# A change to a kernel

A Trainium2 kernel in Tile. Each change is traced through the code before it is run; then its result is given, and at the end why.

## The inputs

From the reference program:

~~~python
D_MODEL = 1024
BATCH = 1
SEQ = 1024
DEPTH = 1
DEC_BATCH = 8
DEC_SEQ = 16
PAST_LEN = 128
CHUNK = 64
MIX_WIDTH = D_MODEL
HEAD_DIM = 64
RWKV_WIDTH = MIX_WIDTH // 2
RWKV_HEADS = RWKV_WIDTH // HEAD_DIM
ATT_WIDTH = MIX_WIDTH - RWKV_WIDTH
ATT_HEADS = ATT_WIDTH // HEAD_DIM
DECAY_LORA = 64
ICLR_LORA = 64
GATE_LORA = 128
RWKV_COLS = 3 * RWKV_WIDTH + DECAY_LORA + ICLR_LORA + GATE_LORA
RWKV_SPLITS = [RWKV_WIDTH, 2 * RWKV_WIDTH, 3 * RWKV_WIDTH,
               3 * RWKV_WIDTH + DECAY_LORA, 3 * RWKV_WIDTH + DECAY_LORA + ICLR_LORA]
ATT_COLS = 3 * ATT_WIDTH
IN_COLS = RWKV_COLS + ATT_COLS
LEFT_CHUNKS = 8
ATT_WINDOW = LEFT_CHUNKS * CHUNK
BAND = ATT_WINDOW + CHUNK
REL_MAX = 128
N_REL = 2 * REL_MAX + 1
D_FF = 2816
NORM_EPS = 1e-5
GN_EPS = 64e-5
NEG_INF = -1e30
kernel_name = "rwkv7_chunkband_hymba_macaron_step"
_first_inputs = setup_inputs
_narrow_inputs = setup_inputs
~~~

The reference program's inputs, by name, type and shape:

~~~text
x_prompt: float32 [1, 1024, 1024]
x_sample: float32 [8, 16, 1024]
state_shift: float32 [1, 8, 1792]
state_wkv: float32 [1, 8, 8, 64, 64]
cache_attn_k: float32 [1, 8, 8, 128, 64]
cache_attn_v: float32 [1, 8, 8, 128, 64]
norm_ff1: float32 [1, 1024]
w_ff1_gate: float32 [1, 1024, 2816]
w_ff1_up: float32 [1, 1024, 2816]
w_ff1_down: float32 [1, 2816, 1024]
norm_mix: float32 [1, 1024]
w_in: float32 [1, 1024, 3328]
mu_shift: float32 [1, 1792]
w0: float32 [1, 512]
w_lora_up: float32 [1, 64, 512]
a0: float32 [1, 512]
a_lora_up: float32 [1, 64, 512]
g_lora_up: float32 [1, 128, 512]
k_k: float32 [1, 512]
k_a: float32 [1, 512]
r_k: float32 [1, 8, 64]
ln_x_w: float32 [1, 512]
ln_x_b: float32 [1, 512]
rel_bias: float32 [1, 8, 257]
w_out: float32 [1, 1024, 1024]
norm_ff2: float32 [1, 1024]
w_ff2_gate: float32 [1, 1024, 2816]
w_ff2_up: float32 [1, 1024, 2816]
w_ff2_down: float32 [1, 2816, 1024]
norm_final: float32 [1024]
~~~

## The kernel

This version passes the check below. Parts that the changes do not touch are left out, as marked.

~~~python
import math
from contextlib import ExitStack
import concourse.bass as bass
import concourse.tile as tile
from concourse import mybir
from concourse.masks import make_identity
from concourse._compat import with_exitstack
F32 = mybir.dt.float32
F32R = mybir.dt.float32r
AF = mybir.ActivationFunctionType
ALU = mybir.AluOpType
AX = mybir.AxisListType
PSUM = bass.MemoryType.PSUM
P = 128
DM = 1024
KC = DM // P
NPT = 8
NT = 9
T = NT * P
TG = 384
DFF = 2816
NF = DFF // P
NB, NQ = 8, 16
HD = 64
NPAIR = 4
NH = 2 * NPAIR
NRC = 14
L = 32
NG = 5
NCK = 8 * NG
SPAN = 1 + 1024 + NB * (NQ + 1)
DECAY = math.exp(-0.5)
NEG = -1e30
V_FF1, V_MIX, V_FF2, V_MU, V_W0, V_A0, V_KK, V_KA, V_LW, V_LB, V_RK, V_N = (
    0, 8, 16, 24, 38, 42, 46, 50, 54, 58, 62, 66)
class _K:
    pass
def _flat(t):
    return t.rearrange("p c l -> p (c l)")
PARTS = ((0, 320), (640, 256))
HEAD_ORDER = (0, 2, 4, 6, 1, 3, 5, 7)
HEADS = (slice(0, HD), slice(HD, P))
QK = [(p, kind) for p in range(NPAIR) for kind in range(2)]
NQK = 8
def _bank(k, name):
    return k.psum.tile([P, 512], F32, tag=k.ptag, bufs=k.pbufs, name=name)
def _constants(k, a):
    nc = k.nc
    c = k.const
    def t(shape, name):
        return c.tile(shape, F32, tag=name, name=name)
    k.ident = t([P, P], "ident")
    make_identity(nc, k.ident)
    k.mhalf = t([P, 8], "mhalf")
    nc.gpsimd.memset(k.mhalf, -0.5)
    k.vec = t([P, V_N], "vec")
def _vectors(k, parts, queue):
    nc = k.nc
    r, n = parts[0][0], sum(x[1] for x in parts)
    rows = k.h.tile([n, P], F32, tag="vrows", bufs=1, name="vrows")
    for r0, m, ap in parts:
        queue.dma_start(rows[r0 - r:r0 - r + m, :], ap.rearrange("(c p) -> c p", p=P))
    ps = _bank(k, "ps_v")
    nc.tensor.transpose(ps[:, :n], rows, k.ident[:n, :n])
    nc.vector.tensor_copy(k.vec[:, r:r + n], ps[:, :n])
def _more_vectors(k, a):
    nc = k.nc
    def t(shape, name):
        return k.const.tile(shape, F32, tag=name, name=name)
# ... lines 70 to 80 left out
def _bias_tables(k, a):
# ... lines 82 to 84 left out
    room = k.xgp.tile([P, KC * TG], F32, tag="xg", bufs=6, name="room")
    tab = room[:8, 0:257]
    nc.scalar.dma_start(tab, a["rel_bias"][0])
    ext = room[:8, 384:768]
    nc.gpsimd.memset(ext, 0.0)
    nc.vector.tensor_scalar(ext[:, 127:384], tab, tab[:, 0:1], None, ALU.subtract)
    extd = k.tc.dram_tile([8, 384], F32, name="ext_d")
    nc.scalar.dma_start(extd, ext)
    k.maskb = room[:, 768:768 + P].rearrange("p (b q) -> p b q", q=NQ)
    nc.gpsimd.memset(k.maskb, 0.0)
    for step, base in ((-1, 0), (1, NQ - 1)):
# ... lines 96 to 98 left out
    for p in range(NPAIR):
        yield
        buf = k.xgp.tile([P, KC * TG], F32, tag="xg", bufs=6, name="bias")
# ... lines 102 to 122 left out
def _split(k, dst, raw):
    k.nc.scalar.activation(dst[:, 0], raw, AF.Copy)
    k.nc.gpsimd.tensor_tensor(dst[:, 1], raw, dst[:, 0].bitcast(F32), ALU.subtract)
def _load_w(k, src, shape, rearr, **kw):
    raw = k.w.tile([P, k.raww], F32, tag="raw", bufs=k.nraw, name="raw")[:, :DM]
    if len(shape) == 2:
        raw = raw.rearrange("p (a b) -> p a b", b=shape[1])
    k.wq.dma_start(raw, src.rearrange(rearr, **kw) if rearr else src)
    pool, nspl = k.spl
    d = pool.tile([P, 2] + shape, F32R, tag="spl", bufs=nspl, name="spl")
    _split(k, d, raw)
    return d
def _cols(k, w, f0):
    return _load_w(k, w[:, f0:f0 + P], [KC, P], "(c p) f -> p c f", p=P)
def _rms(k, x, junk):
    nc = k.nc
    ss = k.sm.tile([P, 1], F32, tag="ss", name="ss")
    rs = k.sm.tile([P, 1], F32, tag="rs", name="rs")
    nc.scalar.activation(junk, x, AF.Square, accum_out=ss)
    nc.vector.tensor_scalar(rs, ss, 1.0 / DM, 1e-5, ALU.mult, ALU.add)
    nc.gpsimd.tensor_tensor(ss, rs, k.mhalf[:, 0:1], ALU.pow)
    return ss
def _xg_tile(k):
    return k.xgp.tile([P, KC, TG], F32R, tag="xg", bufs=6, name="xg")
def _norm_t(k, v0, rooms):
    nc = k.nc
    for g in range(3):
        xns = []
        for i in range(3 * g, 3 * g + 3):
            xn = next(rooms)
            rs = _rms(k, k.x[i], xn)
            nc.vector.tensor_scalar(xn, k.x[i], rs, None, ALU.mult)
            xns.append(xn)
        yield
        hi, lo = _xg_tile(k), _xg_tile(k)
        for c in range(KC):
            ps = _bank(k, "ps_n")
            for j in range(3):
                nc.tensor.transpose(ps[:, j * P:(j + 1) * P], xns[j][:, c * P:(c + 1) * P], k.ident)
            gain = k.vec[:, v0 + c:v0 + c + 1]
            nc.scalar.activation(hi[:, c], ps[:, :TG], AF.Copy, scale=gain)
            nc.vector.scalar_tensor_tensor(
                lo[:, c], ps[:, :TG], gain, hi[:, c].bitcast(F32), ALU.mult, ALU.subtract)
        k.xg.append((hi, lo))
        yield
def _mm_cols(k, ps, w, g):
    while len(k.xg) <= g:
        next(k.norm)
    hi, lo = k.xg[g]
    mm = k.nc.tensor.matmul
    for c in range(KC):
        mm(ps, w[:, 0, c], hi[:, c], start=c == 0, stop=False)
        mm(ps, w[:, 0, c], lo[:, c], start=False, stop=False)
        mm(ps, w[:, 1, c], hi[:, c], start=False, stop=c == KC - 1)
def _x_forms(k, part, xns):
    nc = k.nc
    o, n = PARTS[part]
    FX, FT = k.F[part]
    def turned(c, half):
        ps = k.turn(part, c)
        t = o + half * n
        end = t + n
        while t < end:
            i, r = divmod(t, P)
            m = min(P - r, end - t)
            at = t - o - half * n
            nc.tensor.transpose(ps[:, at:at + m], xns[i - o // P][r:r + m, c * P:c * P + P],
                                k.ident[r:r + m, r:r + m])
            t += m
        return ps[:, :n]
    for c in range(4):
        buf = k.bsp.tile([P, k.bsw], F32, tag=k.bst, bufs=k.nbs, name="bs")
        bs = buf[:, :4 * n].rearrange("p (j n) -> p j n", n=n)
        x11, x12, x21, x22 = [turned(cc, half) for cc, half in ((c, 0), (c, 1), (c + 4, 0), (c + 4, 1))]
        for j, ps in enumerate((x11, x21, x22)):
            nc.scalar.activation(FX[:, 0, j, c], ps, AF.Copy)
            nc.vector.tensor_tensor(FX[:, 1, j, c], ps, FX[:, 0, j, c].bitcast(F32), ALU.subtract)
        sub = lambda out, x, y: nc.vector.tensor_tensor(bs[:, out], x, y, ALU.subtract)
        nc.scalar.activation(bs[:, 2], x12, AF.Copy)
        sub(0, bs[:, 2], x11)
        sub(1, x22, bs[:, 0])
        sub(2, x22, bs[:, 2])
        sub(3, x21, bs[:, 1])
        nc.scalar.activation(FT[:, 0, :, c], bs, AF.Copy)
        hi = FT[:, 0, :, c].bitcast(F32)
        nc.vector.tensor_tensor(FT[:, 1, 0, c], bs[:, 0], hi[:, 0], ALU.subtract)
        nc.gpsimd.tensor_tensor(FT[:, 1, 1:4, c], bs[:, 1:4], hi[:, 1:4], ALU.subtract)
        yield
def _form_tile(pool, part, forms):
    return pool.tile([P, 2, forms, 4, PARTS[part][1]], F32R, tag=f"F{forms}", bufs=1, name="F")
def _w_forms(k, src):
    nc = k.nc
    raw = k.w.tile([P, KC, 2 * P], F32, tag="raw", bufs=2, name="raw")
    nc.sync.dma_start(raw, src.rearrange("(c p) f -> p c f", p=P))
    a11, a12 = raw[:, 0:4, 0:P], raw[:, 4:8, 0:P]
    a21, a22 = raw[:, 0:4, P:2 * P], raw[:, 4:8, P:2 * P]
    def form(x):
        d = k.w.tile([P, 2, 4, P], F32R, tag="frm", bufs=7, name="frm")
        nc.scalar.activation(d[:, 0], x, AF.Copy)
        nc.gpsimd.tensor_tensor(d[:, 1], x, d[:, 0].bitcast(F32), ALU.subtract)
        return d
    def comb(x, y, op):
        d = k.w.tile([P, 4, P], F32, tag="cmb", bufs=3, name="cmb")
        nc.vector.tensor_tensor(d, x, y, op)
        return d
    yield form(a11), 0, "a"
    s1 = comb(a21, a22, ALU.add)
    yield form(s1), 3, "c"
    s2 = comb(s1, a11, ALU.subtract)
    yield form(s2), 4, "a"
    yield form(a12), 1, "b"
    yield form(comb(a11, a21, ALU.subtract)), 5, "a"
    yield form(comb(a12, s2, ALU.subtract)), 2, "c"
    yield form(a22), 6, "a"
def _gate_up(k, wg, wu, hd, m, between=None, gates=None, lead=()):
    nc = k.nc
    hs = [k.hx.tile([P, 2, 2, n], F32, tag=f"hs{p}", bufs=1, name="hs") for p, (o, n) in enumerate(PARTS)]
    for up, w in enumerate((wg, wu)):
        source = gates if gates and not up else _w_forms(k, w[:, 2 * m * P:2 * m * P + 2 * P])
        forms = list(lead) if m == 0 and not up else list(source)
        state = [{}, {}]
        turns = [(t, p) for t in range(7) for p in range(2)]
        if m == 0 or (up and m == NF // 2 - 1):
            turns = [(t, p) for p in range(2) for t in range(7)]
        if m == 0 and not up:
            turns = [(t, p) for p in range(2) for t in range(k.lead)]
            turns += [(t, p) for t in range(k.lead, 7) for p in range(2)]
        for t, p in turns:
            if m == 0 and not up and (t, p) == (0, 1):
                between()
            if t == len(forms):
                forms.append(next(source))
            frm, j, bank = forms[t]
            n = PARTS[p][1]
            st = state[p]
            new = bank not in st
            if new:
                tag = "a" if bank == "a" else "bc"
                st[bank] = k.psum.tile([P, 512], F32, tag=f"{tag}{p}", bufs=2, name="pa" if bank == "a" else "pb")[:, :n]
            ps = st[bank]
            F, jj = (k.F[p][0], j) if j < 3 else (k.F[p][1], j - 3)
            for c in range(4):
                kw = dict(skip_group_check=True)
                nc.tensor.matmul(ps, frm[:, 0, c], F[:, 0, jj, c], start=new and c == 0, stop=False, **kw)
                nc.tensor.matmul(ps, frm[:, 0, c], F[:, 1, jj, c], start=False, stop=False, **kw)
                nc.tensor.matmul(ps, frm[:, 1, c], F[:, 0, jj, c], start=False, stop=c == 3, **kw)
            scale = 0.5 if up else 1.0
            def keep(name):
                r = k.w.tile([P, 320], F32, tag="r", bufs=4, name="r")[:, :n]
                nc.scalar.activation(r, ps, AF.Copy, scale=scale)
                st[name] = r
            def whole(r, f, half):
                h = hs[p][:, f, half]
                y = k.hx.tile([P, k.ny], F32, tag="y", bufs=k.nyb, name="y")[:, :n]
                nc.vector.scalar_tensor_tensor(y, ps, scale, st[r], ALU.mult, ALU.add)
                if up:
                    nc.gpsimd.tensor_tensor(h, h, y, ALU.mult)
                else:
                    nc.scalar.activation(h, y, AF.Silu)
            if t == 0:
                keep("m1")
            elif t == 1:
                keep("m5")
            elif t == 2:
                keep("u2")
            elif t == 3:
                whole("m1", 0, 0)
            elif t == 4:
                whole("m5", 1, 1)
            elif t == 5:
                whole("u2", 0, 1)
            else:
                h = hs[p][:, 1, 0]
                if up:
                    nc.vector.scalar_tensor_tensor(h, ps, scale, h, ALU.mult, ALU.mult)
                    o = PARTS[p][0]
                    (nc.scalar if m == NF // 2 - 1 else nc.sync).dma_start(hd[m][:, :, o:o + 2 * n], hs[p].rearrange("p f h n -> p f (h n)"))
                else:
                    nc.scalar.activation(h, ps, AF.Silu)
def _gain(k, src, pool, tag):
    gain = pool.tile([P, DM], F32, tag=tag, bufs=1, name="gain")
    k.nc.scalar.dma_start(gain, src[None, :].to_broadcast([P, DM]))
    return gain
def _gate_up_banks(k, s, pool):
    k.psum = pool(s, "psum_a", space=PSUM)
    def turn(part, c):
        tag = ("a", "bc")[c // 4] + str(1 if part else c % 2)
        return k.psum.tile([P, 512], F32, tag=tag, bufs=2, name="ps_n")
    k.turn = turn
def _down_w(k, wd, f):
    raw = k.w.tile([P, DM], F32, tag="raw", bufs=k.nraw, name="raw")
    k.nc.sync.dma_start(raw, wd[f * P:(f + 1) * P, :])
    pool, n = k.dspl[f % len(k.dspl)]
    d = pool.tile([P, 2, DM], F32R, tag="spl", bufs=n, name="spl")
    _split(k, d, raw)
    return d
def _down(k, s, pool, wd, hd, xd, done, beside=(), then=None):
# ... lines 320 to 323 left out
    k.h = hp[0]
    if len(k.dspl) == 1:
        k.dspl.append((pool(s, "wb"), 2))
    hp.append(pool(s, "hb"))
    k.xp = pool(s, "xb")
    k.psum, k.ptag, k.pbufs = pool(s, "psum_b", space=PSUM), "g", 8
    k.x = [k.xp.tile([P, DM], F32, tag=f"x{i}", bufs=1, name="x") for i in range(NT)]
    for m in range(NF // 2):
        d = [_down_w(k, wd, f) for f in (2 * m, 2 * m + 1)]
        raw = hp[0].tile([P, 2, T], F32, tag="hr", bufs=1, name="hr")
        nc.sync.dma_start(raw, hd[m])
        h = hp[m % 2].tile([P, 2, 2, T], F32R, tag="h", bufs=1, name="h")
        for f in range(2):
# ... lines 337 to 339 left out
        if 1 <= m <= NT:
            xin = k.xp.tile([P, DM], F32, tag="xin", bufs=1, name="xin")
            nc.sync.dma_start(xin, xd[m - 1])
        if m == NF // 2 - 1 and then is not None:
            then()
        for i in range(NT):
            if i == 1 and 1 <= m <= NT:
                nc.vector.tensor_tensor(k.x[m - 1], k.x[m - 1], xin, ALU.add)
            if m and i in (3, 6):
                next(beside, None)
            a = slice(i * P, (i + 1) * P)
            for n in range(2):
# ... lines 352 to 364 left out
def _shift_mix(k, out, cur, prev, c):
    nc = k.nc
    nc.scalar.activation(out, prev, AF.Copy, scale=k.vec[:, V_MU + c:V_MU + c + 1])
    nc.vector.scalar_tensor_tensor(out, cur, k.omu[:, c:c + 1], out, ALU.mult, ALU.add)
def _sample_view(t):
    return t[:, 1025:SPAN].rearrange("p (b l) -> p b l", l=NQ + 1)
def _project(k, a):
# ... lines 372 to 375 left out
    k.kso = io.tile([P, NH, HD], F32, tag="kso", bufs=1, name="kso")
    st = pr.tile([NB * NRC, P], F32, tag="st", bufs=1, name="st")
    nc.scalar.dma_start(st, a["state_shift"][0].rearrange("b (c p) -> (b c) p", p=P))
    ps = k.psum.tile([P, 512], F32, tag="g", name="ps_st")
    nc.tensor.transpose(ps[:, :NB * NRC], st, k.ident[:NB * NRC, :NB * NRC])
    stt = pr.tile([P, NB, NRC], F32, tag="stt", bufs=1, name="stt")
    nc.vector.tensor_copy(stt.rearrange("p b c -> p (b c)"), ps[:, :NB * NRC])
    last = pr.tile([P, NB + 1, NRC], F32, tag="last", bufs=1, name="last")
    def shifted(c):
        wt = k.first.pop(0) if k.first else _cols(k, w, c * P)
        pt = pr.tile([P, SPAN], F32, tag="pt", bufs=4, name="pt")
# ... lines 387 to 389 left out
        for g in range(3):
            ps = k.psum.tile([P, 512], F32, tag="g", name="ps_p")
# ... lines 392 to 401 left out
    def low(c, **kw):
        pt = shifted(c)
        sv = _sample_view(pt)
        m = pr.tile([P, T], F32, name="low", **kw)
        _shift_mix(k, m[:, :1024], pt[:, 1:1025], pt[:, 0:1024], c)
        ms = m[:, 1024:].rearrange("p (b l) -> p b l", l=NQ)
        _shift_mix(k, ms, sv[:, :, 1:], sv[:, :, :NQ], c)
        return m
    wa = low(12, tag="low", bufs=2)
# ... lines 411 to 427 left out
    ps = k.psum.tile([P, 512], F32, tag="g", name="ps_l")
    nl = (NB + 1) * NRC
    nc.tensor.transpose(ps[:nl, :P], last.rearrange("p b c -> p (b c)"), k.ident)
    lt = pr.tile([nl, P], F32, tag="st", bufs=1, name="lt")
    nc.vector.tensor_copy(lt, ps[:nl, :P])
    nc.sync.dma_start(k.o["shift_p"][0].rearrange("b (c p) -> (b c) p", p=P), lt[0:NRC])
    nc.sync.dma_start(k.o["shift_s"][0].rearrange("b (c p) -> (b c) p", p=P), lt[NRC:nl])
def _attention_inputs(k, a):
    nc = k.nc
# ... lines 437 to 444 left out
    for half in range(2):
        cols = slice(v0 + 256 * half, v0 + 256 * half + 256)
        wv = [_load_w(k, w[4 * P * j:4 * P * (j + 1), cols], [4, 256], "(c p) f -> p c f", p=P) for j in range(2)]
        for i in range(NT):
            hi, lo = k.xg[i // 3]
            s = slice((i % 3) * P, (i % 3) * P + P)
            ps = k.psum.tile([P, 512], F32, tag="g", name="ps_av")
# ... lines 452 to 456 left out
            t = io.tile([P, 4, HD], F32, tag="ev", bufs=4, name="vt")
            nc.scalar.activation(_flat(t), ps[:, :256], AF.Copy)
            hs = slice(4 * half, 4 * half + 4)
            k.aq.dma_start(k.vd[i, :, 256 * half:256 * half + 256], _flat(t))
            if 4 <= i < NPT:
                k.aq.dma_start(
                    k.o["cv_p"][0, 0, hs, (i - 4) * P:(i - 3) * P, :].rearrange("h t d -> t h d"), t)
            elif i == NPT:
                _caches_out(k, "cv_s", t, hs)
def _caches_out(k, name, t, heads=slice(0, NH)):
    for b in range(NB):
        k.aq.dma_start(k.o[name][0, b, heads].rearrange("h t d -> t h d"), t[b * NQ:(b + 1) * NQ])
def _attention_in(k, w, p, kind):
# ... lines 470 to 472 left out
    def tile(dt, name):
        return k.io.tile([P, TG], dt, tag="ev", bufs=4, name=name)
    d = k.tc.dram_tile([2, 2, HD, T], F32, name=f"qk{kind}{p}")
    (k.kd if kind else k.qd)[p] = d
    for g in range(3):
        s = slice(g * TG, g * TG + TG)
        ps = k.psum.tile([P, 512], F32, tag="g", name="ps_qk")
# ... lines 480 to 482 left out
        nc.vector.scalar_tensor_tensor(lo, ps[:, :TG], scale, hi.bitcast(F32), ALU.mult, ALU.subtract)
        for j, t in enumerate((hi, lo)):
            k.aq.dma_start(d[j, :, :, s].rearrange("h d t -> (h d) t"), t.bitcast(F32))
        if g == 0 or (g == 1 and kind == 0):
            continue
        raw = tile(F32, "qk")
# ... lines 489 to 493 left out
        tiles = (4, 5) if g == 1 else (6, 7, 8)
        tp = k.psum.tile([P, 512], F32, tag="g", name="ps_ko")
        for j, i in enumerate(tiles):
            nc.tensor.transpose(tp[:, j * P:j * P + P], raw[:, (i - 3 * g) * P:(i - 3 * g + 1) * P], k.ident)
        ko = tile(F32, "ko").rearrange("p (i h d) -> p i h d", h=2, d=HD)
        n = len(tiles)
        nc.scalar.activation(ko[:, :n].rearrange("p i h d -> p (i h d)"), tp[:, :n * P], AF.Copy)
        ck = k.o["ck_p"][0, 0, 2 * p:2 * p + 2, (tiles[0] - 4) * P:tiles[0] * P - 2 * P, :]
# ... lines 502 to 505 left out
def _prepare_constants(k, a):
    nc = k.nc
    def t(shape, name):
        return k.pr.tile(shape, F32, tag=name, bufs=1, name=name)
# ... lines 510 to 531 left out
    k.lora = [t([P, 512], "lora_w"), t([P, 512], "lora_a")]
    for j, name in enumerate(("w_lora_up", "a_lora_up")):
        nc.gpsimd.memset(k.lora[j], 0.0)
        nc.sync.dma_start(k.lora[j][HEADS[j]], a[name][0])
    k.gw = t([P, 512], "lora_g")
    nc.sync.dma_start(k.gw, a["g_lora_up"][0])
def _rwkv_prepare(k, p, low, pr, pk, pv):
    for g in range(NG):
        q = _prepare_tokens(k, p, g, low, pr, pk, pv)
        _prepare_more(k)
        k.begun.append(q)
def _prepare_more(k):
    if k.scaled:
        _prepare_products(k, k.scaled.pop(0))
    if k.begun:
        _prepare_chunks(k, k.begun[0])
        k.scaled.append(k.begun.pop(0))
def _prep_bank(k, name):
    return k.psr.tile([P, 512], F32, tag="r", bufs=3, name=name)
def _prepare_tokens(k, p, g, low, pr, pk, pv):
# ... lines 552 to 561 left out
    def tmp(name, l=ln):
        return k.pr.tile([P, 8, l], F32, tag="t", bufs=k.nt, name=name)
    mixed = []
    for j, src in enumerate((pr, pk, pv)):
        if g < 4:
            cur = src[:, t0 + 1:t0 + 257].rearrange("p (c l) -> p c l", l=ln)
# ... lines 568 to 571 left out
        m = tmp("mix", ln if j == 1 else L)
        if j != 1 and ln < L:
            nc.gpsimd.memset(m, 0.0)
        _shift_mix(k, m[:, :, :ln], cur, prev, 4 * j + p)
        mixed.append(m)
    q.r, q.k, q.v = mixed
    ps = _prep_bank(k, "ps_wa")
# ... lines 579 to 598 left out
    q.rn = k.pr.tile([P, 4], F32, tag="rn", bufs=2, name="rn")
# ... lines 600 to 602 left out
def _prepare_chunks(k, q):
# ... lines 604 to 610 left out
    def col(r0):
        return k.vec[:, r0 + p:r0 + p + 1]
    def unit(name):
        return k.pr.tile([P, 8, 2 * L], F32, tag="u", bufs=k.nu, name=name)
    rnb = k.pr.tile([P, 4, HD], F32, tag="t", bufs=k.nt, name="rnb")
# ... lines 616 to 633 left out
def _prepare_products(k, q):
# ... lines 635 to 641 left out
    def col(r0):
        return k.vec[:, r0 + p:r0 + p + 1]
    def unit(name):
        return k.pr.tile([P, 8, 2 * L], F32, tag="u", bufs=k.nu, name=name)
# ... lines 646 to 666 left out
    vt = k.pr.tile([P, 2, P], F32, tag="vtok", bufs=2, name="vtok")
# ... lines 668 to 674 left out
    gb = k.pr.tile([P, 2, 8 * L], F32, tag="u", bufs=k.nu, name="gb")
# ... lines 676 to 681 left out
def _invert(k, *parts):
    nc = k.nc
    am = k.iv.tile([P, L, L], F32, tag="inv_a", bufs=k.niv, name="inv_a")
    w = k.iv.tile([P, L, L], F32, tag="inv_w", bufs=k.niv, name="inv_w")
    n, rows = 0, []
    for p, g0, g1 in parts:
        rows.append(slice(n, n + 16 * (g1 - g0)))
        n += 16 * (g1 - g0)
        nc.sync.dma_start(am[rows[-1]], k.ad[p][g0:g1].rearrange("g h c s t -> (g h c) s t"))
    nc.gpsimd.memset(w, 0.0)
    nc.gpsimd.memset(_flat(w)[:, 0:L * L:L + 1], 1.0)
    for s in range(L - 1):
        r, m = s + 1, L - 1 - s
        u = k.iv.tile([P, r, m], F32, tag="inv_t", bufs=2, name="inv_t")
# ... lines 696 to 698 left out
    for (p, g0, g1), r in zip(parts, rows):
        nc.sync.dma_start(k.inv[p][:, g0:g1].rearrange("s g x t -> (g x) s t"), w[r])
def _chunk_constants(k, a):
    nc = k.nc
    def t(shape, name):
        return k.rw.tile(shape, F32, tag=name, bufs=1, name=name)
    k.wst = [t([P, NPAIR, 2, 2, P], f"wst{i}") for i in range(2)]
    for w in k.wst:
        nc.vector.tensor_copy(w[0:HD].rearrange("r p e i (h d) -> r (p e i h) d", d=HD),
                              k.ident[0:HD, None, 0:HD].to_broadcast([HD, 4 * NH, HD]))
def _rwkv_load(k, i):
# ... lines 710 to 714 left out
    if j == 0:
        k.tt = rw.tile([P, 2, 8, L], F32, tag="tt", bufs=2, name="tt")
        nc.sync.dma_start(k.tt.rearrange("s a c t -> s (a c t)"), k.inv[:, :, g].rearrange("b s x t -> (b s) (x t)"))
    q.tt = k.tt[:, :, cj]
    q.mov = rw.tile([P, 4, NH, HD], F32, tag="mov", bufs=2, name="mov")
    nc.sync.dma_start(q.mov[HD:HD + L].rearrange("r c h d -> r c (h d)"),
                      k.vmd[g][:, j].rearrange("(c r) x -> r c x", r=L))
    q.wout = rw.tile([P, NH, 4, 2 * L], F32, tag="wout", bufs=2, name="wout")
    nc.sync.dma_start(q.wout[0:HD], k.ard[g].rearrange("(h d) c l -> d h c l", d=HD)[:, :, cj])
    nc.sync.dma_start(q.wout[HD:P].rearrange("r h c l -> r h (c l)"), k.grd[g][:, :, cj].rearrange("h r c l -> r h (c l)"))
    q.wst = k.wst[i % 2]
    for e in range(2):
        nc.sync.dma_start(q.wst[HD:P, :, e].rearrange("r p i x -> r p (i x)"),
                          k.wsd[g][:, HEADS[e], 2 * j:2 * j + 2].rearrange("p r i x -> r p (i x)"))
    n = 4 * (L if g < 4 else NQ)
    t0 = 256 * g + j * n
    q.gb = rw.tile([P, NPAIR, 2, n], F32, tag="gb", bufs=2, name="gb")
    nc.sync.dma_start(q.gb.rearrange("p b g t -> p (b g) t"), k.gb[:, :, :, t0:t0 + n].rearrange("p b g t -> p (b g) t"))
    return q
def _post_bank(k, name):
    return k.psc.tile([P, 512], F32, tag="p", bufs=1, name=name)
def _sample_states(k, a, j, mov):
    nc = k.nc
    for p in range(NPAIR):
        sin = k.rw.tile([P, 4, HD], F32, tag="sin", bufs=4, name="sin")
        nc.sync.dma_start(sin, a["state_wkv"][0, 4 * j:4 * j + 4, 2 * p:2 * p + 2].rearrange("b h v k -> (h v) b k"))
        ps = _post_bank(k, "ps_si")
        for b in range(4):
            nc.tensor.transpose(ps[0:HD, b * P:(b + 1) * P], sin[:, b], k.ident)
        nc.scalar.copy(mov[0:HD, :, 2 * p:2 * p + 2].rearrange("r b h d -> r b (h d)"),
                       ps[0:HD].rearrange("p (b x) -> p b x", x=P))
def _rwkv_run(k, a, i, pq, q, nq):
# ... lines 747 to 749 left out
    q.y = rw.tile([P, 4, 2, HD], F32, tag="y", bufs=2, name="y")
    post = iter(()) if pq is None else _rwkv_post(k, i - 1, pq)
    fin = None
    if i == 7:
        fin = rw.tile([HD, 1, NH, HD], F32, tag="y", bufs=2, name="fin")
    for c in range(4):
# ... lines 756 to 764 left out
        wx = rw.tile([P, 2, HD], F32, tag="wx", bufs=2, name="wx")
# ... lines 766 to 774 left out
        py = _post_bank(k, "ps_yc")[:, :P].rearrange("p (a d) -> p a d", a=2)
        for hh in HEAD_ORDER:
            s = slice(L * (hh // 2), L * (hh // 2) + L)
            mm(py[s, hh % 2], wout[:, hh, L:], mov[:, hh], start=True, stop=True)
        if i == 7 and c == 3:
            nxt = fin[:, 0]
        elif i >= 8:
# ... lines 782 to 788 left out
        nc.scalar.copy(q.y[:, c], py)
        next(post, None)
        if c == 1 and 7 <= i < 2 * NG - 1:
            _sample_states(k, a, i - 7, nq.mov)
    if i == 2 * NG - 1:
        for _ in _rwkv_post(k, i, q):
            pass
    if i == 7:
        _state_out(k, fin, lambda p: k.o["wkv_p"][0, 0:1, 2 * p:2 * p + 2])
    elif i >= 8:
        b0 = 4 * (i - 8)
        _state_out(k, q.mov, lambda p: k.o["wkv_s"][0, b0:b0 + 4, 2 * p:2 * p + 2])
def _state_out(k, st, dst):
    nc = k.nc
    n = st.shape[1]
    for p in range(NPAIR):
        ps = _post_bank(k, "ps_so")
        for b in range(n):
            nc.tensor.transpose(ps[:, b * HD:(b + 1) * HD], st[0:HD, b, 2 * p:2 * p + 2].rearrange("r h d -> r (h d)"),
                                k.ident[0:HD, 0:HD])
        so = k.rw.tile([P, 4, HD], F32, tag="so", bufs=2, name="so")
        nc.scalar.activation(_flat(so[:, :n]), ps[:, :n * HD], AF.Copy)
        nc.sync.dma_start(dst(p).rearrange("b h v k -> (h v) b k"), so[:, :n])
def _rwkv_post(k, i, q):
    nc = k.nc
# ... lines 814 to 816 left out
    m = rw.tile([P, NH], F32, tag="gn_m", bufs=2, name="gn_m")
# ... lines 818 to 820 left out
    sq = rw.tile([P, NH, HD], F32, tag="gn_sq", bufs=1, name="gn_sq")
    nc.scalar.activation(sq, y, AF.Square)
    yield
    s = rw.tile([P, NH], F32, tag="gn_s", bufs=2, name="gn_s")
# ... lines 825 to 834 left out
    o = rw.tile([P, NPAIR, 4 * ln], F32, tag="yo", bufs=1, name="yo")
# ... lines 836 to 841 left out
    t, c0 = divmod(t0, TG)
    nc.sync.dma_start(k.mixd[t][:, 0:NPAIR, c0:c0 + 4 * ln], o)
    yield
def _rwkv(k, a):
    _chunk_constants(k, a)
    k.cbank = k.psc.tile([P, 512], F32, tag="c", bufs=1, name="ps_c")
    n = 2 * NG
    pq, q = None, _rwkv_load(k, 0)
    k.nc.vector.memset(q.mov[0:HD, 0], 0.0)
    for i in range(n):
        nq = _rwkv_load(k, i + 1) if i + 1 < n else None
        _rwkv_run(k, a, i, pq, q, nq)
        pq, q = q, nq
        yield
def _attention_load(k, p):
    at = k.at
    dq = k.aq
    q = _K()
    q.ks = [at.tile([P, T], F32R, tag="kt", bufs=4, name="kt") for h in range(2)]
    q.v = at.tile([P, NT, P], F32, tag="v", bufs=2, name="v")
    q.bias = at.tile([P, 4, 256], F32, tag="bias", bufs=k.nbias, name="bias")
    q.qs = []
    for c in range(3):
        s = slice(TG * c, TG * c + TG)
        q.qs.append(at.tile([P, 2, 2, TG], F32R, tag="q", bufs=3, name="q"))
        for half in HEADS:
            dq.dma_start(q.qs[c][half].rearrange("d j h t -> d (j h) t").bitcast(F32),
                           k.qd[p][:, :, :, s].rearrange("j h d t -> d (j h) t"))
        if c == 0 or p == 0:
            cols = s if p == 0 else slice(0, T)
            for h in range(2):
# ... lines 873 to 879 left out
def _sample_load(k, p, a, q):
    at = k.at
    qn = at.tile([P, 4, 2, NQ], F32, tag="qs", bufs=1, name="qs")
    k.aq.dma_start(qn.rearrange("p b e l -> p (b e l)"), k.qs[p])
    q.qz = at.tile([P, 4, 2, 2, NQ], F32, tag="z", bufs=1, name="qz")
# ... lines 885 to 887 left out
    q.ck = at.tile([P, NB, 2, HD], F32, tag="ck", bufs=1, name="ck")
    q.cv = at.tile([P, NB, 2, HD], F32, tag="cv", bufs=1, name="cv")
# ... lines 890 to 892 left out
    q.kc = at.tile([P, NB, P], F32, tag="kc", bufs=1, name="kc")
def _sample_keys(k, q, b):
    ps = k.psum.tile([P, 512], F32, tag="a", bufs=2, name="ps_kc")
    for j in range(4):
        k.nc.tensor.transpose(ps[:, j * P:j * P + P], q.ck[:, b + j].rearrange("p h d -> p (h d)"), k.ident)
    k.nc.vector.tensor_copy(_flat(q.kc[:, b:b + 4]), ps)
def _attention_scores(k, q, i, h):
    nc = k.nc
    mm = nc.tensor.matmul
    at = k.at
# ... lines 903 to 905 left out
    def scores(ps, c0, n):
        for j in range(2):
            mm(ps, q.qs[i // 3][:, j, h, t:t + P], q.ks[h][:, c0:c0 + n], start=j == 0, stop=j == 1)
    ps = k.psum.tile([P, 1024], F32, tag="s", bufs=2, name="ps_s")
# ... lines 910 to 927 left out
    nm = at.tile([P, 1], F32, tag="nm", bufs=4, name="nm")
    nc.vector.tensor_reduce(nm, ps[:, :n], AX.X, ALU.max, negate=True)
    u.e = at.tile([P, 5 * P], F32, tag="e", bufs=2, name="e")
    sm = at.tile([P, 1], F32, tag="sum", bufs=4, name="sum")
# ... lines 932 to 935 left out
def _attention_turn(k, u):
    nc = k.nc
    u.pt = k.at.tile([P, 5 * P], F32, tag="ptr", bufs=4, name="ptr")
    for c0 in range(0, u.n, 512):
        c1 = min(u.n, c0 + 512)
        pp = k.psum.tile([P, 512], F32, tag="a", bufs=2, name="ps_pt")
        for j in range(c0, c1, P):
            nc.tensor.transpose(pp[:, j - c0:j - c0 + P], u.e[:, j:j + P], k.ident)
        nc.scalar.copy(u.pt[:, c0:c1], pp[:, :c1 - c0])
def _attention_out(k, p, us):
    nc = k.nc
    mm = nc.tensor.matmul
    po = k.psum.tile([P, 512], F32, tag="a", bufs=2, name="ps_o")
    i = us[0].i
    if i < NPT:
        nj = us[0].n // P
        for j in range(nj):
            for u in us:
                hs = HEADS[u.h]
                mm(po[hs, :P], u.q.v[:, u.j0 + j, hs], u.pt[:, j * P:(j + 1) * P], start=j == 0, stop=j == nj - 1)
    else:
        for u in us:
            hs = HEADS[u.h]
            mm(po[hs, :P], u.q.v[:, NPT, hs], u.pt[:, P:2 * P], start=True, stop=True)
        for b in range(NB):
            s = slice(b * NQ, b * NQ + NQ)
# ... lines 962 to 964 left out
    if j == 0:
        k.am = k.at.tile([P, 3, P], F32, tag="am", bufs=2, name="am")
# ... lines 967 to 969 left out
def _attention(k, a):
    units = [(p, i, h) for p in range(NPAIR) for i in range(NT) for h in range(2)]
    done = []
    q = nq = None
    for n in range(len(units) + 2):
        if n < len(units):
            p, i, h = units[n]
            if (i, h) == (0, 0):
                q = nq or _attention_load(k, p)
                nq = None
                _sample_load(k, p, a, q)
            elif (i, h) == (4, 0) and p + 1 < NPAIR:
                nq = _attention_load(k, p + 1)
            done.append(_attention_scores(k, q, i, h))
            if h == 1 and i in (5, 6):
                _sample_keys(k, q, 4 * (i - 5))
        if 0 <= n - 1 < len(units):
            _attention_turn(k, done[n - 1])
        if n >= 2 and units[n - 2][2] == 1:
            _attention_out(k, units[n - 2][0], done[n - 3:n - 1])
        yield
def _out_weights(k, w, cs):
    return [_load_w(k, w[c * P:(c + 1) * P, :], [DM], None) for c in cs]
def _mix_load(k, x, xd, i):
    g, j = divmod(i, 3)
    mix = k.w.tile([P, KC, P], F32, tag="raw", bufs=k.nraw, name="mix")
    k.nc.sync.dma_start(mix, k.mixd[g][:, :, j * P:j * P + P])
    k.nc.sync.dma_start(x, xd[i])
    return mix
def _mix_split(k, mix):
    nc = k.nc
    s = k.mxp.tile([P, 2, KC, P], F32R, tag="mx", bufs=2, name="mx")
    nc.scalar.activation(s[:, 0], mix, AF.Copy)
    nc.vector.tensor_tensor(s[:, 1], mix, s[:, 0].bitcast(F32), ALU.subtract)
    return s
def _out_proj(k, ws, s, x, steps=((0, KC),)):
    nc = k.nc
    mm = nc.tensor.matmul
    bank = [k.psum.tile([P, 512], F32, tag="g", name="ps_wo") for n in range(2)]
# ... lines 1009 to 1012 left out
            for c in range(c0, c1):
                mm(ps, s[:, 0, c], ws[c][:, 0, b], start=c == 0, stop=False)
                mm(ps, s[:, 0, c], ws[c][:, 1, b], start=False, stop=False)
                mm(ps, s[:, 1, c], ws[c][:, 0, b], start=False, stop=c == KC - 1)
        yield
    for n in range(2):
        b = slice(512 * n, 512 * n + 512)
        nc.vector.tensor_tensor(x[:, b], bank[n], x[:, b], ALU.add)
@with_exitstack
def tile_encoder_step(ctx: ExitStack, tc: tile.TileContext, *aps):
    a = dict(zip(_INS, aps[:len(_INS)]))
    o = dict(zip(("y_p", "y_s", "shift_p", "wkv_p", "ck_p", "cv_p", "shift_s", "wkv_s", "ck_s", "cv_s"),
                 aps[len(_INS):]))
    nc = tc.nc
    k = _K()
    k.nc, k.tc, k.o, k.dq, k.wq, k.aq = nc, tc, o, nc.sync, nc.sync, nc.scalar
    k.qd, k.kd, k.qs, k.bias = {}, {}, {}, {}
    k.nraw, k.raww, k.nspl, k.nt, k.nu = 2, DM, 4, 20, 7
    def pool(stack, name, side="left", **kw):
        kw.setdefault("bufs", 1)
        return stack.enter_context(tc.tile_pool(name=name, side=side, reuse_waits="tile", **kw))
    def x_rows(i):
        return a["x_prompt"][0, i * P:(i + 1) * P, :] if i < NPT else a["x_sample"].rearrange("b t d -> (b t) d")
    k.const = ctx.enter_context(tc.tile_pool(name="const", bufs=1))
    k.sm = ctx.enter_context(tc.tile_pool(name="sm", bufs=4))
    xd = [tc.dram_tile([P, DM], F32, name=f"xd{i}") for i in range(NT)]
    k.pc = k.const.tile([P, NPAIR, NCK], F32, name="pc")
    k.ard = [tc.dram_tile([NH * HD, 8, 2 * L], F32, name=f"ard{g}") for g in range(NG)]
    k.grd = [tc.dram_tile([NH, 2 * L, 8, 2 * L], F32, name=f"grd{g}") for g in range(NG)]
    k.wsd = [tc.dram_tile([NPAIR, P, 4, P], F32, name=f"wsd{g}") for g in range(NG)]
    k.vmd = [tc.dram_tile([P, 2, NH * HD], F32, name=f"vmd{g}") for g in range(NG)]
    k.ad = [tc.dram_tile([NG, 2, 8, L, L], F32, name=f"ad{p}") for p in range(NPAIR)]
    k.inv = tc.dram_tile([NPAIR, L, NG, 16, L], F32, name="inv")
    k.gb = tc.dram_tile([P, NPAIR, 2, T], F32, name="gb")
    k.mixd = [tc.dram_tile([P, KC, TG], F32, name=f"mix{g}") for g in range(3)]
    with ExitStack() as s_rw, ExitStack() as s_xg:
        hd = [tc.dram_tile([P, 2, T], F32, name=f"hd{m}") for m in range(NF // 2)]
        w = [a[f"w_ff1_{name}"][0] for name in ("gate", "up", "down")]
        with ExitStack() as sr, ExitStack() as s:
            k.F = [(_form_tile(pool(sr, "fx", "right"), 0, 3), _form_tile(pool(s, "ft"), 0, 4))]
            f1 = pool(s, "f1")
            k.ny, k.nyb = 4 * PARTS[0][1], 3
            k.hx = pool(s, "hx")
            k.w = pool(s, "wa")
            k.bsp, k.bst, k.nbs, k.bsw = k.hx, "y", 3, k.ny
            k.lead, k.raww = 5, 2 * DM
            _gate_up_banks(k, s, pool)
            _constants(k, a)
            gain = _gain(k, a["norm_ff1"][0], k.hx, "hs1")
            def normed(i, x):
                nc.sync.dma_start(x, x_rows(i))
                junk = k.hx.tile([P, 4 * 320], F32, tag="hs0", bufs=1, name="junk")
                rs = _rms(k, x, junk[:, :DM])
                nc.vector.scalar_tensor_tensor(x, x, rs, gain, ALU.mult, ALU.mult)
                return x
            hold = f1.tile([P, 2 * 3 * 4 * PARTS[1][1]], F32, tag="F3", bufs=1, name="hold")
            xns = [normed(i, hold[:, i * DM:(i + 1) * DM]) for i in range(5)]
            gates = _w_forms(k, w[0][:, 0:2 * P])
            lead = [next(gates)]
            for _ in _x_forms(k, 0, xns):
                pass
            rest = [k.w.tile([P, DM], F32, tag="frm", bufs=7, name="xn") for _ in range(2)]
            two = k.w.tile([P, 2 * DM], F32, tag="raw", bufs=2, name="xn")
            rest += [two[:, :DM], two[:, DM:]]
            xns = [normed(5 + i, x) for i, x in enumerate(rest)]
            k.F.append((_form_tile(f1, 1, 3), _form_tile(f1, 1, 4)))
            _gate_up(k, w[0], w[1], hd, 0, lambda: [None for _ in _x_forms(k, 1, xns)], gates, lead)
            for m in range(1, NF // 2):
                _gate_up(k, w[0], w[1], hd, m)
            k.raww = DM
        k.w = pool(s_xg, "w2", "right")
        k.nraw, k.spl = 2, (k.w, 3)
        k.dspl = [k.spl]
        k.xgp = pool(s_xg, "xg1", "right")
        with ExitStack() as s:
            k.xg = []
            norm = None
            def rooms():
                t = k.hp[1].tile([P, 2 * 2 * T], F32, tag="h", bufs=1, name="xn")
                for j in range(4):
                    yield t[:, j * DM:(j + 1) * DM]
                t = k.hp[0].tile([P, 2 * T], F32, tag="hr", bufs=1, name="xn")
                for j in range(2):
                    yield t[:, j * DM:(j + 1) * DM]
                k.first = [_cols(k, a["w_in"][0], c * P) for c in (12, 13)]
                t = k.w.tile([P, 2 * DM], F32, tag="spl", bufs=3, name="xn")
                for j in range(2):
                    yield t[:, j * DM:(j + 1) * DM]
                yield k.w.tile([P, DM], F32, tag="raw", bufs=k.nraw, name="xn")
            def done(i):
                nc.scalar.dma_start(xd[i], k.x[i])
                if i in (2, 5, 8):
                    next(norm)
                if i in (4, 7):
                    next(norm)
            def then():
                nonlocal norm
                norm = _norm_t(k, V_MIX, rooms())
            _down(k, s, pool, w[2], hd, [x_rows(i) for i in range(NT)], done, _bias_tables(k, a), then)
            k.norm = norm
        s_pr = ExitStack()
        k.pr = pool(s_pr, "pr")
        k.psr = pool(s_pr, "psum_r", space=PSUM, bufs=3)
        k.io = pool(s_xg, "io", "right")
        k.psum = pool(s_xg, "psum_g", space=PSUM, side="right", bufs=5)
        k.pbufs = 5
        k.iv = pool(s_xg, "iv", "right")
        k.niv = 2
        k.wq = nc.sync
        _prepare_constants(k, a)
        _project(k, a)
        s_pr.close()
        _invert(k, (3, 0, 2))
        _invert(k, (2, 2, NG), (3, 2, NG))
        k.rw = pool(s_rw, "rw")
        k.psc = pool(s_rw, "psum_c", space=PSUM)
        chain = _rwkv(k, a)
        for _ in range(3):
            next(chain)
        _attention_inputs(k, a)
        s_xg.close()
# ... lines 1134 to 1137 left out
        with ExitStack() as s:
# ... lines 1139 to 1143 left out
            for _ in chain:
                for _ in range(6):
                    next(units, None)
            ws = _out_weights(k, a["w_out"][0], range(k.nspl))
            for _ in units:
                pass
    hd = [tc.dram_tile([P, 2, T], F32, name=f"he{m}") for m in range(NF // 2)]
    w = [a[f"w_ff2_{name}"][0] for name in ("gate", "up", "down")]
    with ExitStack() as s:
        f0 = pool(s, "f0")
        k.F = [(_form_tile(f0, 0, 3), _form_tile(f0, 0, 4))]
        k.hx = pool(s, "hx")
        k.ny, k.nyb = DM, 2
        with ExitStack() as sx:
            xa = pool(sx, "xa")
            k.mxp = k.bsp = pool(sx, "mx")
            k.bst, k.nbs, k.bsw = "bs", 1, 4 * PARTS[0][1]
            s_ps = s.enter_context(ExitStack())
            k.psum, k.ptag, k.pbufs = pool(s_ps, "psum3", space=PSUM, bufs=8), "g", 8
            k.turn = lambda part, c: _bank(k, "ps_n")
            s_wx = ExitStack()
            k.wx = pool(s_wx, "wx", "right")
            k.spl = (k.wx, KC - k.nspl)
            xs = [xa.tile([P, DM], F32, tag=f"x{i}", name="x") for i in range(5)]
            xs += [k.hx.tile([P, 4 * n], F32, tag=f"hs{p}", bufs=1, name="x")[:, :DM] for p, (o, n) in enumerate(PARTS)]
            xs += [k.hx.tile([P, DM], F32, tag="y", bufs=2, name="x") for _ in range(2)]
            mixes = [_mix_load(k, xs[i], xd, i) for i in range(2)]
            gain = _gain(k, a["norm_ff2"][0], k.mxp, "gain")
            ws += _out_weights(k, a["w_out"][0], range(k.nspl, KC))
            xns = []
            split = [_mix_split(k, m) for m in mixes]
            begun = [_out_proj(k, ws, split[i], xs[i], ((0, 4), (4, KC))) for i in range(2)]
            for b in begun:
                next(b)
            for i in range(NT):
                x = xs[i]
                if i < 2:
                    b = begun[i]
                else:
                    b = _out_proj(k, ws, split[i], x)
                if i + 2 < NT:
                    mixes.append(_mix_load(k, xs[i + 2], xd, i + 2))
                for _ in b:
                    pass
                if i + 2 < NT:
                    split.append(_mix_split(k, mixes[i + 2]))
                nc.sync.dma_start(xd[i], x)
                rs = _rms(k, x, k.mxp.tile([P, 4 * 320], F32, tag="bs", bufs=1, name="junk")[:, :DM])
                nc.vector.scalar_tensor_tensor(x, x, rs, gain, ALU.mult, ALU.mult)
                xns.append(x)
                if i == 4:
                    part = _x_forms(k, 0, xns[:5])
                elif i > 4:
                    next(part)
            s_wx.close()
            s3.close()
            f1 = pool(s, "f1", "right")
            k.F.append((_form_tile(f1, 1, 3), _form_tile(f1, 1, 4)))
            k.bsp, k.nbs, k.bsw = pool(s, "bs2", "right"), 2, 4 * PARTS[1][1]
            s_ps.close()
        k.w = pool(s, "wa")
        k.lead = 7
        _gate_up_banks(k, s, pool)
        for m in range(NF // 2):
            _gate_up(k, w[0], w[1], hd, m, lambda: [None for _ in _x_forms(k, 1, xns[5:])])
    with ExitStack() as s:
        def finish(i):
            y = k.w.tile([P, DM], F32, tag="raw", bufs=k.nraw, name="y")
            rs = _rms(k, k.x[i], y)
            nc.vector.scalar_tensor_tensor(y, k.x[i], rs, gain, ALU.mult, ALU.mult)
            if i < NPT:
                nc.sync.dma_start(o["y_p"][0, i * P:(i + 1) * P, :], y)
            else:
                nc.sync.dma_start(o["y_s"].rearrange("b t d -> (b t) d"), y)
        k.w = pool(s, "w4")
        k.nraw, k.dspl = 2, [(k.w, 4)] * 2
        gp = pool(s, "gain", "right")
        gain = gp.tile([P, DM], F32, tag="gain", bufs=1, name="gain")
        nc.sync.dma_start(gain, a["norm_final"][None, :].to_broadcast([P, DM]))
        _down(k, s, pool, w[2], hd, xd, finish)
_INS = ["x_prompt", "x_sample", "state_shift", "state_wkv", "cache_attn_k", "cache_attn_v",
        "norm_ff1", "w_ff1_gate", "w_ff1_up", "w_ff1_down", "norm_mix", "w_in", "mu_shift", "w0",
        "w_lora_up", "a0", "a_lora_up", "g_lora_up", "k_k", "k_a", "r_k", "ln_x_w", "ln_x_b",
        "rel_bias", "w_out", "norm_ff2", "w_ff2_gate", "w_ff2_up", "w_ff2_down", "norm_final"]
_OUTS = [(1, 1024, 1024), (8, 16, 1024),
         (1, 1, 1792), (1, 1, 8, 64, 64), (1, 1, 8, 512, 64), (1, 1, 8, 512, 64),
         (1, 8, 1792), (1, 8, 8, 64, 64), (1, 8, 8, 16, 64), (1, 8, 8, 16, 64)]
def kernel(**inputs):
    import numpy as _np
    import concourse.bacc as _bacc
    import concourse.tile as _tile
    from concourse import mybir as _mybir
    from concourse.bass_utils import run_bass_kernel_spmd as _run
    nc = _bacc.Bacc("TRN2", target_bir_lowering=False, num_devices=1)
    arrays, args = {}, []
    for name in _INS:
        a = _np.ascontiguousarray(inputs[name])
        arrays[f"in_{name}_dram"] = a
        args.append(nc.dram_tensor(f"in_{name}_dram", a.shape, _mybir.dt.from_np(a.dtype), kind="ExternalInput").ap())
    for i, shape in enumerate(_OUTS):
        args.append(nc.dram_tensor(f"out_{i}_dram", shape, _mybir.dt.float32, kind="ExternalOutput").ap())
    with _tile.TileContext(nc) as tc:
        tile_encoder_step(tc, *args)
    r = _run(nc, [arrays], core_ids=[0])
    return tuple(r.results[0][f"out_{i}_dram"] for i in range(len(_OUTS)))
~~~

## The check

Each version is built for the chip and then run in the instruction-level simulator with its race detector on. The run must end, and the outputs must be finite and agree with the reference within bounds. A version can fail by a data race, a semaphore race, a deadlock, NaN or inf, wrong values, a read of memory that it has not written, or a refusal by the build. The simulator fills memory that was never written with NaN and refuses most reads of bytes that still belong to an earlier tile. Tile gives a tile its slot at its first write; tiles of one tag take their slots in the order in which the code first writes them, while other ready work may be reordered; a deadlock over slots is found when the kernel is built.

## Change 1, to the kernel above

~~~diff
--- before.py
+++ after.py
@@ -1059,24 +1059,34 @@
             _gate_up_banks(k, s, pool)
             _constants(k, a)
             gain = _gain(k, a["norm_ff1"][0], k.hx, "hs1")
-            def normed(i, x):
-                nc.sync.dma_start(x, x_rows(i))
+            def normed(x):
                 junk = k.hx.tile([P, 4 * 320], F32, tag="hs0", bufs=1, name="junk")
                 rs = _rms(k, x, junk[:, :DM])
                 nc.vector.scalar_tensor_tensor(x, x, rs, gain, ALU.mult, ALU.mult)
                 return x
             hold = f1.tile([P, 2 * 3 * 4 * PARTS[1][1]], F32, tag="F3", bufs=1, name="hold")
-            xns = [normed(i, hold[:, i * DM:(i + 1) * DM]) for i in range(5)]
+            xns = [hold[:, i * DM:(i + 1) * DM] for i in range(5)]
+            for i in range(5):
+                nc.sync.dma_start(xns[i], x_rows(i))
             gates = _w_forms(k, w[0][:, 0:2 * P])
             lead = [next(gates)]
-            for _ in _x_forms(k, 0, xns):
-                pass
             rest = [k.w.tile([P, DM], F32, tag="frm", bufs=7, name="xn") for _ in range(2)]
             two = k.w.tile([P, 2 * DM], F32, tag="raw", bufs=2, name="xn")
             rest += [two[:, :DM], two[:, DM:]]
-            xns = [normed(5 + i, x) for i, x in enumerate(rest)]
+            for i, x in enumerate(rest):
+                nc.sync.dma_start(x, x_rows(5 + i))
+            for x in xns:
+                normed(x)
+            for c, _ in enumerate(_x_forms(k, 0, xns)):
+                if c < 2:
+                    lead += [next(gates) for _ in range(2)]
             k.F.append((_form_tile(f1, 1, 3), _form_tile(f1, 1, 4)))
-            _gate_up(k, w[0], w[1], hd, 0, lambda: [None for _ in _x_forms(k, 1, xns)], gates, lead)
+            def between():
+                for x in rest:
+                    normed(x)
+                for _ in _x_forms(k, 1, rest):
+                    pass
+            _gate_up(k, w[0], w[1], hd, 0, between, gates, lead)
             for m in range(1, NF // 2):
                 _gate_up(k, w[0], w[1], hd, m)
             k.raww = DM
~~~

### Trace

1. Hunks in order.
- `normed(x)` loses its DMA. It still takes `junk` from `k.hx`, tag "hs0", bufs=1, and reads `gain` (tag "hs1").
- `hold` (tag "F3") is sliced into five row tiles, with five plain `nc.sync.dma_start` calls.
- `_x_forms(k, 0, xns)` moves below the creation of `rest` (two tag "frm" tiles and one tag "raw" tile), and four DMAs fill `rest`.
- `normed` then runs on the five `xns`. During `_x_forms` part 0, `lead` grows by two forms after c=0 and two after c=1 (tags "frm", "cmb").
- The callback `between()` now runs `normed` on the four `rest` tiles and then `_x_forms(k, 1, rest)`. It is passed to `_gate_up` for m=0.

2. Row loads. `hold` has 2*3*4*256 = 6144 columns, and the five slices end at 5120. `x_rows(0..4)` goes to `xns[0..4]` and `x_rows(5+i)` to `rest[0..3]`, so rows 5 to 8 are all loaded. Every slice is written by its DMA before `_rms` reads it. `normed` works in place, so its ignored return value loses nothing; `_x_forms` receives the same APs. In part 1, `i - o // P` with o=640 gives i-5, which matches `rest`.

3. Does the "frm" tag (bufs=7) overflow? First writes come in the order form 0, two xn tiles, then forms 1 to 4 from `lead += [next(gates) for _ in range(2)]` at c=0 and c=1. That totals 1+2+4 = 7 slots. An xn tile is DM*4 = 4096 bytes and a form is 2*4*128*4 = 4096 bytes, so sizes agree. Form 5 is the eighth and waits for a release; it is requested only at t=5. Up to that point the count fits.

4. Tag "cmb" (bufs=3). s1 is first, s2 second, and a11-a21 (form 4) third. The fourth, for form 5, needs one slot released, and s1's will do; s1's readers are `form(s1)` and `comb(s1, a11, ...)`, both earlier. Tag "raw" (bufs=2) holds the gate weights and `two`; the next one belongs to the up weights. Both close here.

5. Form order in `lead`. The generator yields j = 0, 3, 4, 1, 5 for the first five, and `forms = list(lead)` in `_gate_up` keeps that order. The test `if t == len(forms)` is first true at t=5, where `next(source)` resumes the same generator `gates`. Indices match `t`.

6. When does `between()` run? For m=0 and not up, with `k.lead` = 5, `turns` is (0,0),(1,0),(2,0),(3,0),(4,0),(0,1),(1,1),...,(4,1), then (5,0),(5,1),(6,0),(6,1). The callback fires at `(t, p) == (0, 1)`, which is the sixth turn.

7. What has been written by then? Turn (3,0) calls `whole("m1", 0, 0)`, which does `nc.scalar.activation(h, y, AF.Silu)` with `h = hs[0][:, 0, 0]`. `hs[0]` is the tile `tag=f"hs{p}", bufs=1`, that is tag "hs0". This is its first write, so it takes the only "hs0" slot at turn (3,0). Turn (4,0) writes `hs[0][:, 1, 1]`.

8. Question: where do the four junk tiles in `between` get their slot? They are `k.hx.tile([P, 4 * 320], F32, tag="hs0", bufs=1)`, first written by the Square activation in `_rms`. In code order that follows the first write of `hs[0]`, and same-tag first writes keep code order. Previously the four `normed` calls preceded `_gate_up`, so their junk tiles came before `hs[0]`. Now the first of them must wait for `hs[0]` to be released.

9. When can `hs[0]` be released? Its accessors include Silu writes at (5,0) and (6,0), then for the up weights the `h, h, y` products, and last the `dma_start(hd[m][:, :, o:o + 2 * n], hs[p]...)` at up t=6. All of them must finish before junk is written. Could the scheduler run them ahead of the callback's work? Turn (5,0) needs form 5, the eighth "frm" tile. The seven slots hold forms 0 to 4, each still to be read by the part 1 matmuls, and the two xn tiles, still to be read by `_x_forms(k, 1, rest)`.

10. The cycle closes. Part 1 matmuls read `k.F[1]`, written by `_x_forms(k, 1, rest)`. That transposes all four `rest` tiles, each modified in place by `normed`. The first `normed` needs `rs` from `_rms`, whose Square writes `junk`. Junk waits for `hs[0]`; `hs[0]` waits for form 5; form 5 waits for a "frm" slot; each "frm" slot waits for part 1 or for `normed` of the xn tiles. No reordering breaks this, since each link is a data dependence or a held slot.

11. Remaining places. `gain` sits in "hs1" and `hs[1]` is first written at (3,1), after the last `normed` in code, so that tag alone has no inversion. Tag "y" (bufs=3) tiles from (3,0) and (4,0) are freed by their Silu reads before the `bs` tiles in `_x_forms` part 1 need slots. `F3` for part 1 follows `hold`, whose readers are all in the part 0 transposes. PSUM tags "a1" and "bc1" serve part 1 turns as before; part 0 accumulators hold "a0" and "bc0". None of these adds an earlier fault.

12. Weighing. The inversion on "hs0" is met on every schedule, as the slots are allocated, so the build should find it before any instruction is simulated. No race or wrong value comes ahead of it. The expected result is a deadlock over slots.

Verdict before the run: it deadlocks (chance of passing: 3 in 100).

### Result

The version deadlocked.

~~~text
DeadlockException: Deadlock detected!
Tile raw_692 (needed by I-693, InstDMACopy from kernel.py::216) is waiting for a slot of tag 'raw' (without tag= or offset=, a tile's tag is its name) of pool 'wa' (bufs=2); all of that tag's slots are held by raw_149, xn_156.
Tile frm_630 (needed by I-631, InstActivation from kernel.py::221) is waiting for a slot of tag 'frm' (without tag= or offset=, a tile's tag is its name) of pool 'wa' (bufs=7); all of that tag's slots are held by frm_151, frm_229, frm_234, frm_268, frm_273, xn_154, xn_155.
Tile junk_417 (needed by I-420, InstActivation from kernel.py::141) is waiting for a slot of tag 'hs0' of pool 'hx' (bufs=1); all of that tag's slots are held by hs_340.
If the tiles on a line above must be live at the same time, raise bufs= for their tag or give some of them another tag.
  line 1255, in kernel: with _tile.TileContext(nc) as tc:
~~~

## Trying a fix

Steps 8 to 10 found it: `junk_417` waits for the single `hs0` slot, held by `hs_340`, while `frm_630` finds all seven `frm` slots held, `xn_154` and `xn_155` included. The `raw_692` line follows from the same stall. The deferred junk needs a slot freed without `between()`.

~~~diff
--- before.py
+++ after.py
@@ -1061,5 +1061,5 @@
             gain = _gain(k, a["norm_ff1"][0], k.hx, "hs1")
             def normed(x):
-                junk = k.hx.tile([P, 4 * 320], F32, tag="hs0", bufs=1, name="junk")
+                junk = k.hx.tile([P, k.ny], F32, tag="y", bufs=k.nyb, name="junk")
                 rs = _rms(k, x, junk[:, :DM])
                 nc.vector.scalar_tensor_tensor(x, x, rs, gain, ALU.mult, ALU.mult)
~~~

Tag `y` has three slots of 1280 columns, the old junk width, so the pool does not grow. Before the callback only the tiles of (3,0) and (4,0) precede the deferred junk there, and both end at Silu reads that need only part 0 and forms in `lead`. The `bs` tiles follow the junk in code order. `gain` still precedes `hs[1]`. The remaining risk is a fault hidden behind the build's deadlock. Chance of passing: 88 in 100.

The patched version passed the check.

The run confirms that moving the junk to tag `y` cures the deadlock; the version was not run on a chip. The deferred norms and the early forms both stay, and the junk now shares three slots with the `y` and `bs` tiles. The forecast's "only the tiles of (3,0) and (4,0) precede" is false for the tag: five junk and four `bs` tiles of part 0 come first.

## Why change 1 failed

The deciding rule is that a tile gets its slot at its first write, and that tiles of one tag are first written in code order; it comes from the stated check. Before the change, all nine `normed` calls stood ahead of `_gate_up`, so every junk tile had its slot before `hs[0]` was first written, and none waited for it.

On a chip. The build stops while the instructions are being ordered, so no program exists and nothing reaches a chip.

The trace in hindsight. The forecast was right, by the real cause. Step 8 decided it, with steps 9 and 10 closing the cycle through the full "frm" tag.

One false statement, without effect on the verdict: step 11 says of `hold` "whose readers are all in the part 0 transposes". The Square in `_rms` and the in-place `scalar_tensor_tensor` of `normed` read it too, for all five slices.

Step 4 closed "raw", yet the message lists it as waiting too; that wait follows from the cycle. The patched version left "hs1" as it was and passed, which bears out step 11's view of that tag: `hs[1]` is created before the last read of `gain` but first written after it. No step rested on left-out lines.

To carry over. When a call that takes scratch from a tag moves to a later place in the code, list the tiles of that tag that are now first written before the scratch. If they can hold all of the tag's slots, check whether the last access of each waits for the work that needs the scratch, either by data or through a slot of another tag that this work must free.
